# A change to a kernel

A Trainium2 kernel in Tile for eight cores. Each change is traced through the code before it is run; then its result is given, and at the end why.

## The inputs

From the reference program:

~~~python
D_MODEL = 1024
BATCH = 1
SEQ = 512
DEPTH = 1
CHUNK = 64
RET_HEADS = 8
RET_QK_DIM = 64
RET_V_DIM = 128
DSA_HEADS = 8
DSA_HEAD_DIM = 64
DSA_KV_LATENT = 128
IDX_HEADS = 8
IDX_DIM = 64
IDX_TOPK = 256
Q_BLOCK = 128
N_BUCKETS = 32
MAX_DISTANCE = 128
N_GROUPS = 4
EXPERTS_PER_GROUP = 4
N_EXPERTS = N_GROUPS * EXPERTS_PER_GROUP
EXPERT_FF = 256
EXPERT_TOPK = 2
MOE_BLOCK = 4096
ROPE_BASE = 10000.0
NORM_EPS = 1e-6
GN_EPS = 1e-5
IN_SPLITS = (RET_HEADS * RET_QK_DIM, RET_HEADS * RET_QK_DIM, RET_HEADS * RET_V_DIM, RET_HEADS * RET_V_DIM,
             DSA_HEADS * DSA_HEAD_DIM, DSA_KV_LATENT, IDX_HEADS * IDX_DIM, IDX_DIM, IDX_HEADS)
D_IN = sum(IN_SPLITS)
kernel_name = "chunk_causal_retention_dsa_hmoe_block"
_drawn_inputs = setup_float32
def setup_float32(seed: int = 0) -> dict:
    key = jax.random.key(0)
    ks = jax.random.split(key, 24)
    f = jnp.float32
    L, D = DEPTH, D_MODEL
    RV = RET_HEADS * RET_V_DIM
    DV = DSA_HEADS * DSA_HEAD_DIM
    def nrm(k, shape, scale):
        return jax.random.normal(k, shape, f) * scale
    def gain(k, shape):
        return 1.0 + 0.05 * jax.random.normal(k, shape, f)
    return {
        "x": nrm(ks[0], (BATCH, SEQ, D), 1.0),
        "c": nrm(ks[1], (BATCH, D), 1.0),
        "w_ada": nrm(ks[2], (L, D, 6 * D), 0.5 * D ** -0.5),
        "b_ada": nrm(ks[3], (L, 6 * D), 0.01),
        "norm_mix_g": gain(ks[4], (L, D)),
        "w_in": nrm(ks[5], (L, D, D_IN), D ** -0.5),
        "ret_gn_g": gain(ks[6], (L, RV)),
        "dsa_kv_norm_g": gain(ks[7], (L, DSA_KV_LATENT)),
        "w_dsa_kv_up": nrm(ks[8], (L, DSA_KV_LATENT, 2 * DSA_HEAD_DIM), DSA_KV_LATENT ** -0.5),
        "rel_bias": nrm(ks[9], (N_BUCKETS, DSA_HEADS), 0.5),
        "w_ret_out": nrm(ks[10], (L, RV, D), RV ** -0.5),
        "w_dsa_out": nrm(ks[11], (L, DV, D), DV ** -0.5),
        "w_gate": nrm(ks[12], (L, D, 2 * D), D ** -0.5),
        "b_gate": nrm(ks[13], (L, 2 * D), 0.01),
        "w_o": nrm(ks[14], (L, D, D), D ** -0.5),
        "norm_ffn_g": gain(ks[15], (L, D)),
        "w_group_router": nrm(ks[16], (L, D, N_GROUPS), D ** -0.5),
        "b_group_router": nrm(ks[17], (L, N_GROUPS), 0.01),
        "w_expert_router": nrm(ks[18], (L, D, N_EXPERTS), D ** -0.5),
        "b_expert_router": nrm(ks[19], (L, N_EXPERTS), 0.01),
        "w_exp_gate": nrm(ks[20], (L, N_EXPERTS, D, EXPERT_FF), D ** -0.5),
        "w_exp_up": nrm(ks[21], (L, N_EXPERTS, D, EXPERT_FF), D ** -0.5),
        "w_exp_down": nrm(ks[22], (L, N_EXPERTS, EXPERT_FF, D), EXPERT_FF ** -0.5),
        "norm_final_g": gain(ks[23], (D,)),
    }
def setup_float32(seed=0):
    import zlib
    import numpy as np
    out = dict(_drawn_inputs(seed))
    spreads = {}
    factors = {'b_ada': 4.94,
     'norm_mix_g': 3.725,
     'ret_gn_g': 8.0,
     'dsa_kv_norm_g': 8.0,
     'rel_bias': 4.734,
     'b_gate': 8.0,
     'norm_ffn_g': 3.402,
     'b_group_router': 8.0,
     'b_expert_router': 35.953}
    for name, (base, spread) in spreads.items():
        noise = np.random.default_rng([zlib.crc32(name.encode()), seed]).standard_normal(out[name].shape)
        drawn = base * np.exp(spread * noise) if base else spread * noise
        out[name] = __import__('jax').numpy.asarray(drawn.astype(out[name].dtype))
    for name, factor in factors.items():
        out[name] = (out[name] * factor).astype(out[name].dtype)
    return out
def setup_inputs():
    return {k: jnp.asarray(v).astype(jnp.bfloat16) for k, v in setup_float32(0).items()}
~~~

## The kernel

This version passes the check below. Parts that the changes do not touch are left out, as marked.

~~~python
import math
import ml_dtypes
import numpy as np
import concourse.bass as bass
from concourse import mybir
AF = mybir.ActivationFunctionType
ALU = mybir.AluOpType
AX = mybir.AxisListType
BF = mybir.dt.bfloat16
F16 = mybir.dt.float16
F32 = mybir.dt.float32
I16 = mybir.dt.int16
ALL = [list(range(8))]
RING = ("core_a", "core_b", "hbm")
NEG = -30000.0
NBIAS = 584
ROUNDS = 4
LEVELS = 5 ** ROUNDS
def input_shard_spec():
    return {
        "c": (None, RING),
        "w_ada": (None, RING, None),
        "w_gate": (None, None, RING),
        "b_gate": (None, RING),
        "ret_gn_g": (None, RING),
        "w_exp_gate": (None, RING, None, None),
        "w_exp_up": (None, RING, None, None),
        "w_exp_down": (None, RING, None, None),
    }
def _rel_bucket(rel):
    n = np.abs(rel)
    nf = np.maximum(n, 1).astype(np.float32)
    large = 8 + (np.log(nf / np.float32(8)) / np.float32(math.log(128 / 8)) * np.float32(8)).astype(np.int32)
    large = np.minimum(large, 15)
    return (rel > 0).astype(np.int32) * 16 + np.where(n < 8, n, large)
def _tables():
# ... lines 37 to 39 left out
    E = np.zeros((128, 4, 128))
# ... lines 41 to 74 left out
    cos, sin = np.tile(np.cos(ang), (2, 1)), np.tile(np.sin(ang), (2, 1))
# ... lines 76 to 84 left out
    t["iota"] = np.tile(np.arange(8), (128, 1))
# ... lines 86 to 102 left out
    for h in range(8):
        lg = np.log(1.0 - 2.0 ** (-5.0 - h))
# ... lines 105 to 107 left out
        cs[h, 64:, 0:512], cs[h, 64:, 512:1024] = cos * gk, sin * gk
        cs[h, :, 1152:] = np.exp(lg * 128 * np.arange(4))
    hot = np.zeros((8, 32, NBIAS))
    m = np.arange(NBIAS)
    for c in range(8):
        hot[c, _rel_bucket(m - 455 - 8 * c), m] = 1
    gsel = np.zeros((8, 16, 256))
    for c in range(8):
        for e in range(2):
            gsel[c, 2 * c + e, e * 128 : (e + 1) * 128] = 1
    bf = ml_dtypes.bfloat16
    return blob, cols, E.reshape(128, 512)[:64].astype(np.float32), idb, cs.astype(np.float16), hot.astype(bf), gsel.astype(np.float16), coef.astype(np.float32)
SHARE = dict(
    rl="C8", wa2="C8", w2="C8", ys="D8", wvgg="D8", wa1="G4", hfg="I4", wA="E20", wo="E20", wdo="B8",
    P="G4", hid="G4", sl="H4", PT="I4", hb="I4", sd="H4",
    hf="f2a", u32="f2a", mixa="f2a", hgf="f2b", xn="f2b", mixb="f2b", ht="f2b", u2f="f2c", junk="f2c", vf="f2c", vm="f2d", xoT="f2g", Ef="f2e", gb="f2e",
)
def kernel(tc, ins, outs):
    nc = tc.nc
    V, S, G, T, SP = nc.vector, nc.scalar, nc.gpsimd, nc.tensor, nc.sync
# ... lines 128 to 135 left out
    scr = nc.dram_tensor("bias_scr", [8, NBIAS], BF)
    x, out = ins["x"], outs[0]
    x2 = x.rearrange("b s d -> (b s) d")
    out2 = out.rearrange("b s d -> (b s) d")
# ... lines 140 to 142 left out
    with ExitStack() as es:
        sb = es.enter_context(tc.sbuf_pool(name="sb", bufs=1))
        pp = es.enter_context(tc.psum_pool(name="pp", bufs=4))
        def st(shape, dt, name):
            return sb.tile(shape, dt, name=name, tag=SHARE.get(name, name))
        def ps(shape, name, dt=F32, tag="ps"):
            return pp.tile(shape, dt, name=name, tag=tag)
        m1 = st([128, 16], F32, "m1"); m1g = st([128, 8, 16], F32, "m1g")
        m2 = st([128, 32], F32, "m2"); m2g = st([128, 8, 32], F32, "m2g")
        dq_s = st([128, 8, 64], F16, "dq_s"); dq_r = st([128, 8, 64], F16, "dq_r")
        ikx = st([128, 64], F32, "ikx"); ikg = st([128, 8, 64], F32, "ikg")
        lax = st([128, 64], F16, "lax"); lag = st([128, 8, 64], F16, "lag")
        uo = st([128, 2, 8, 64], F16, "uo"); uG = st([128, 8, 8, 64], F16, "uG")
        rt_s = st([128, 8, 64], F16, "rt_s"); rt_r = st([128, 8, 64], F16, "rt_r")
        gt_s = st([128, 8, 2, 64], F16, "gt_s"); gt_r = st([128, 8, 2, 64], F16, "gt_r")
        u2 = [st([128, 4, 64], BF, f"u2{i}") for i in range(2)]; ug = [st([128, 8, 4, 64], BF, f"ug{i}") for i in range(2)]
        gT = st([16, 64], F16, "gT"); gTg = st([16, 8, 64], F16, "gTg")
        PCS = ((0, 4), (4, 6), (6, 8))
        yr = [st([128, 8, b - a, 64], BF, f"yr{i}") for i, (a, b) in enumerate(PCS)]
        os_ = st([64, 1024], BF, "os_"); w13 = st([128, 2, 2, 8, 256], BF, "w13")
        og = w13[0:64].rearrange("p a b k f -> p (a b k f)").rearrange("p (r d) -> p r d", r=8)
        cc = es.enter_context(tc.collective(
            replica_groups=ALL,
            shared_outs=[t[:] for t in (m1g, m2g, ikg, lag, uG, rt_r, dq_r, gt_r, ug[0], ug[1], gTg, yr[0], yr[1], yr[2])] + [og],
            sems=16))
        sems = list(cc.sems)
        def gather(dst, src, i):
            inc = cc.remote_dma_broadcast_einops(dst, src, remote_sem=sems[i], repeat="R p f -> S p R f")
            cc.wait_inc(sems[i], inc, acquire=[dst])
        def a2a(dst, src, i):
            inc = cc.remote_dma_broadcast_einops(dst, src, remote_sem=sems[i], rearrange="R p S f -> S p R f")
            cc.wait_inc(sems[i], inc, acquire=[dst])
        def gate(ap):
            G.memset(ap, 0.0)
        es.enter_context(tc.manual_schedule())
        identb = st([128, 128], BF, "identb")
# ... lines 179 to 196 left out
        wdkv, wiq, wik, wiw = wA[:, :, 0:128], wA[:, :, 128:640], wA[:, :, 640:704], wA[:, :, 704:712]
        for k in range(8):
            SP.dma_start(wA[:, k], win[:, k, 3584:4296])
        Ef = st([64, 512], F32, "Ef")
# ... lines 201 to 203 left out
        SP.dma_start(blob[:, :nc2], blob_d[:, :nc2])
        def C(nm_):
            a, n = cols[nm_]
            return blob[:, a:a + n]
# ... lines 208 to 211 left out
        hot = st([32, NBIAS], BF, "hot")
# ... lines 213 to 231 left out
        V.memset(lo[:], 0.0)
        def heat(n):
            wps = ps([128, 256], "wps", tag="lg")
            for _ in range(n):
                T.matmul(wps[:], warm[:, 0:128], warm[:], start=True, stop=True)
# ... lines 237 to 251 left out
        junk = st([128, 1024], BF, "junk")
# ... lines 253 to 265 left out
        wikw = st([128, 8, 2, 64], BF, "wikw")
# ... lines 267 to 269 left out
        xoT = st([128, 8, 64], F32, "xoT")
        S.copy(xoT[:], xop[:])
        vT = st([128, 96], F32, "vT")
        V.tensor_copy(vT[:], vps[:])
        ident = st([128, 128], F16, "ident")
        S.copy(ident[:], identb[:])
        dg = st([64, 64], F32, "dg")
        V.tensor_scalar(dg[:], identf[0:64, 0:64], rstd[:], None, op0=ALU.mult)
        rb = ps([128, 64], "rb")
        T.matmul(rb[:], onesf[0:64, :], dg[:], start=True, stop=True)
        heat(11)
        mod1 = st([128, 2, 8], F32, "mod1")
        V.tensor_reduce(mod1[:].rearrange("p s k -> p (s k)"), m1g[:].rearrange("p r m -> p m r"), axis=AX.X, op=ALU.add)
        V.tensor_tensor(mod1[:].rearrange("p s k -> p (s k)"), mod1[:].rearrange("p s k -> p (s k)"), vT[:, 32:48], op=ALU.add)
        gs1 = st([128, 8], F32, "gs1")
        V.scalar_tensor_tensor(gs1[:], mod1[:, 1], 1.0, vT[:, 8:16], op0=ALU.add, op1=ALU.mult)
        xn = st([128, 8, 64], F32, "xn")
        u32 = st([128, 8, 64], F32, "u32")
        for a in range(2):
            ks = slice(4 * a, 4 * a + 4)
            V.tensor_tensor(xn[:, ks], xoT[:, ks], rb[:].unsqueeze(1).to_broadcast([128, 4, 64]), op=ALU.mult)
        for a in range(2):
            ks = slice(4 * a, 4 * a + 4)
            for k in range(4 * a, 4 * a + 4):
                V.tensor_scalar(u32[:, k], xn[:, k], gs1[:, k:k + 1], mod1[:, 0, k:k + 1], op0=ALU.mult, op1=ALU.add)
            S.copy(uo[:, 0, ks], u32[:, ks])
            if a:
                V.tensor_copy(wikw[:, 4:8], wik[:, 4:8].unsqueeze(2).to_broadcast([128, 4, 2, 64]))
            (V if a else G).tensor_tensor(uo[:, 1, ks], u32[:, ks], uo[:, 0, ks], op=ALU.subtract)
        ikp = ps([128, 64], "ikp")
        ikord = [(a, k) for a in range(2) for k in range(8)]
        for j, (a, k) in enumerate(ikord):
            T.matmul(ikp[:], wikw[:, k].rearrange("p a b -> p (a b)"), uo[:, a, k], start=(j == 0), stop=(j == 15))
        S.copy(ikx[:], ikp[:])
        gather(ikg[:], ikx[:], 1)
        gather(uG[:].rearrange("p r k q -> p r (k q)"), uo[:, 0].rearrange("p k q -> p (k q)"), 2)
        gate(blob[0:1, nc2:nc2 + 2])
        def loadw(dst, src, nk, wid):
            for k in range(nk):
                for c in range(0, wid, 512):
                    SP.dma_start(dst[:, k, c:c + 512], src[:, k, c:c + 512])
        ikf = ikg[:].rearrange("p c (j i) -> p j c i", j=8)
        iwp = ps([64, 8], "iwp")
        for a in range(2):
# ... lines 314 to 331 left out
        for a, b in ((0, 512), (512, NBIAS)):
            up = ps([8, b - a], f"up{a}", tag="lg")
            T.matmul(up[:], relb[:], hot[:, a:b], start=True, stop=True)
            ups.append(up)
        ubs = st([8, NBIAS], BF, "ubs")
        S.copy(ubs[:, 0:512], ups[0][:])
        S.copy(ubs[:, 512:], ups[1][:])
        wvgg = st([128, 8, 4, 128], BF, "wvgg")
        wvg = wvgg[:, :, 0:2]
        wg = wvgg[:, :, 2:4].rearrange("p k a b -> p k (a b)")
        SP.dma_start(blob[:, nc2:], blob_d[:, nc2:])
        for s in range(2):
            for k in range(0, 8, 2):
                SP.dma_start(wvg[:, k:k + 2, s], win[:, k:k + 2, 1024 + s * 1024:2048 + s * 1024].rearrange("p k (c d) -> p k c d", c=8)[:, :, bass.ds(pid, 1), :].rearrange("p k o d -> p k (o d)"))
            if not s:
                cs = st([128, 1156], F16, "cs")
                SP.dma_start(cs[:], cs_d[bass.ds(pid, 1)].rearrange("o p f -> p (o f)"))
                gam = st([128, 4], F32, "gam")
                SP.dma_start(scr[:, :], ubs[:])
        ush = st([128, 512], BF, "ush")
        sv = scr[:, :]
        for jj in range(2):
            SP.dma_start(ush[64 * jj:64 * jj + 64], bass.AP(tensor=sv.tensor, offset=64 * jj, ap=[[1, 8], [NBIAS, 8], [1, 512]]))
        for a, b in ((0, 2), (2, 4), (4, 6), (6, 8)):
            SP.dma_start(wg[:, a:b], ins["w_gate"].rearrange("l (k p) d -> p (l k) d", p=128)[:, a:b])
        wxm = st([128, 3, 8], F32, "wxm")
        V.tensor_tensor(wxm[:], wx[:, 1:4], C("hm").unsqueeze(1).to_broadcast([128, 3, 8]), op=ALU.mult)
        wcol = st([128, 3], F32, "wcol")
        V.tensor_reduce(wcol[:], wxm[:], axis=AX.X, op=ALU.add)
        for t in range(1, 4):
            V.tensor_scalar(wsel[:, t, t], C("hq").unsqueeze(1).to_broadcast([128, 2, 16]), wcol[:, t - 1:t], None, op0=ALU.mult)
        rl = st([128, 4, 512], F32, "rl")
        scp = ps([128, 512], "scp")
        def spm(t):
            W = 128 * (t + 1)
            sp_ = ps([128, W], f"sp{t}", tag="lg")
            T.matmul(sp_[:], iqbd[:, t].rearrange("p a b c -> p (a b c)"), ikf[:, 0:2 * (t + 1)], start=True, stop=True)
            if t % 2:
                S.activation(rl[:, t, :W], sp_[:], AF.Relu)
            else:
                V.tensor_scalar(rl[:, t, :W], sp_[:], 0.0, None, op0=ALU.max)
        def scm(t):
            W = 128 * (t + 1)
            T.matmul(scp[:, :W], wsel[:, t].rearrange("p a b c -> p (a b c)"), rl[:, t, :W], start=(t == 3), stop=(t == 1))
# ... lines 376 to 397 left out
        vf = st([128, 512], F32, "vf")
# ... lines 399 to 425 left out
        vm = st([128, 512], F32, "vm")
# ... lines 427 to 433 left out
        msk = st([128, 512], F16, "msk")
        V.tensor_scalar(msk[:], vf[:], th[:], NEG, op0=ALU.is_lt, op1=ALU.mult)
        E = C("Em")
        def uk(k):
            return uG[:, :, k]
        bgh = st([128, 2], F32, "bgh")
# ... lines 440 to 478 left out
        wo = st([128, 8, 1024], BF, "wo")
# ... lines 480 to 484 left out
        dvp = ps([128, 4, 128], "dvp")
# ... lines 486 to 491 left out
        for a in range(2):
            rp = ps([64, 512], f"rp{a}")
            T.matmul(rp[:], rsm[:, 2 * a], qc[:], start=True, stop=False)
            T.matmul(rp[:], rsm[:, 2 * a + 1], qs[:], start=False, stop=True)
            q_ = st([64, 512], F16, f"qkT{a}")
            S.copy(q_[:], rp[:])
            qkT.append(q_)
        rvp = ps([128, 4, 128], "rvp", tag="lg")
        for t in range(4):
            T.matmul(rvp[:, t], rvT[:, t * 128:(t + 1) * 128], C("cen"), start=True, stop=True)
        rv = st([128, 4, 4, 128], F16, "rv")
        S.copy(rv[:, 0], rvp[:])
        for par in range(2):
            pr = slice(par * 64, par * 64 + 64)
            S.copy(dqbd[pr, :, par], dq_r[pr].rearrange("p (m a) (t q) -> p a t m q", a=2, t=4)[:, par])
        gp_ = ps([128, 512], "gp_", tag="lg")
        for k in range(2):
            T.matmul(gp_[:], wvg[:, k, 1], uk(k), start=(k == 0), stop=False)
        sd = st([128, 4, 512], F16, "sd")
        for t in range(4):
            W = 512 - 128 * t
            rsp = ps([128, W], f"rsp{t}")
            T.matmul(rsp[:], qkT[1][:, t * 128:(t + 1) * 128], qkT[0][:, t * 128:], start=True, stop=True)
            S.copy(sd[:, t, :W], rsp[:])
            G.tensor_tensor(sd[:, t, 0:128], sd[:, t, 0:128], cs[:, 1024:1152], op=ALU.mult)
        for n in (2, 3):
            G.tensor_scalar(rv[:, n, 0:4 - n], rv[:, 0, 0:4 - n], gam[:, n:n + 1], None, op0=ALU.mult)
        S.activation(rv[:, 1, 0:3], rvp[:, 0:3], AF.Copy, scale=gam[:, 1:2])
        for k in range(2, 8):
            T.matmul(gp_[:], wvg[:, k, 1], uk(k), start=False, stop=(k == 7))
        v2 = st([128, 4, 128], F16, "v2")
        S.copy(v2[:], dvp[:])
        gth = st([128, 512], F16, "gth"); gf = st([128, 512], F16, "gf")
        S.activation(gth[:], gp_[:], AF.Tanh, scale=0.5)
        S.activation(gf[:], gp_[:], AF.Copy, scale=gnh[:])
        lgs = []
        for t in range(4):
            W = 128 * (t + 1)
            lg = ps([128, W], f"lg{t}", tag="lg")
            T.matmul(lg[:], dqbd[:, t].rearrange("p a b c -> p (a b c)"), dkT[:, :W], start=True, stop=False)
            T.matmul(lg[:], C("perm"), ush[:, 384 - 128 * t:384 - 128 * t + W], start=False, stop=False)
            if t == 0:
                T.matmul(lg[:], E[:, 0:128], C("neg0"), start=False, stop=True)
            lgs.append(lg)
        for t in (3, 2, 1):
            T.matmul(lgs[t][:], E[:, t * 128:(t + 1) * 128], msk[:, :128 * (t + 1)], start=False, stop=True)
        rop = ps([128, 4, 128], "rop")
        for m in range(4):
            for t in range(m + 1):
# ... lines 541 to 545 left out
        G.tensor_tensor(rmu[:, 1], rmu[:, 0], mhalf[:, 0:4], op=ALU.pow)
        gg0 = ps([128, 8, 64], "gg0")
        for k in range(8):
            T.matmul(gg0[:], wg[:, k, 0:128], uk(k), start=(k == 0), stop=(k == 7))
        gg1 = ps([128, 8, 64], "gg1")
        for k in range(3):
            T.matmul(gg1[:], wg[:, k, 128:256], uk(k), start=(k == 0), stop=False)
        P = st([128, 4, 512], F16, "P")
        nm = st([128, 4], F32, "nm"); sm = st([128, 4], F32, "sm"); ri = st([128, 4], F32, "ri")
        dgr = st([128, 4, 128], F16, "dgr")
        PT = st([128, 4, 4, 128], F16, "PT")
        rdg = st([128, 4, 128], F16, "rdg")
        onp = ps([128, 512], "onp")
        order = (3, 2, 1, 0)
        def rden(t):
            V.reciprocal(ri[:, t:t + 1], sm[:, t:t + 1])
            V.tensor_scalar(dgr[:, t], ident[:], ri[:, t:t + 1], None, op0=ALU.mult)
        for t in order:
            W = 128 * (t + 1)
# ... lines 565 to 568 left out
        on = st([128, 4, 128], F16, "on")
        S.copy(on[:], rop[:])
        op_ = ps([128, 4, 2, 4, 16], "op_")
        def trp(t):
            ptp = ps([128, t + 1, 128], f"ptp{t}", tag="lg")
            for k in range(t + 1):
                T.matmul(ptp[:, k], P[:, t, k * 128:(k + 1) * 128], dgr[:, t], start=True, stop=True)
            (S.copy if t in (3, 1) else V.tensor_copy)(PT[:, t, 0:t + 1], ptp[:])
        def pv(t):
            for k in range(t + 1):
                T.matmul(op_[:, t].rearrange("p a b c -> p (a b c)"), v2[:, k], PT[:, t, k], start=(k == 0), stop=(k == t))
        for t in order:
            rden(t)
        trp(3)
        trp(2)
        for m in range(4):
            V.tensor_scalar(rdg[:, m], ident[:], rmu[:, 1, m:m + 1], None, op0=ALU.mult)
        for k in range(3, 8):
            T.matmul(gg1[:], wg[:, k, 128:256], uk(k), start=False, stop=(k == 7))
        trp(1)
        trp(0)
        for m in range(4):
            T.matmul(onp[:, m * 128:(m + 1) * 128], on[:, m], rdg[:, m], start=True, stop=True)
        V.tensor_tensor(rt_s[:].rearrange("p c (j i) -> p j c i", j=8), onp[:].rearrange("p (j c i) -> p j c i", j=8, c=8),
                        sg[:].rearrange("p (c j i) -> p j c i", j=8, c=8), op=ALU.mult)
        a2a(rt_r[:], rt_s[:], 4)
        S.activation(gt_s[:, :, 0], gg0[:], AF.Tanh, bias=bgh[:, 0:1], scale=0.5)
        S.activation(gt_s[:, :, 1], gg1[:], AF.Tanh, bias=bgh[:, 1:2], scale=0.5)
        a2a(gt_r[:].rearrange("p r m q -> p r (m q)"), gt_s[:].rearrange("p r m q -> p r (m q)"), 5)
        for t in order:
            pv(t)
        mps2 = ps([128, 32, 2], "mps2")
        for m in range(32):
            T.matmul(mps2[:, m], wa2[:, m * 128:(m + 1) * 128], scT[:], start=True, stop=True)
        odT = st([128, 4, 4, 16], F16, "odT")
        for par in range(2):
            pr = slice(par * 64, par * 64 + 64)
            S.copy(odT[pr].rearrange("p m t q -> p t m q"), op_[pr, :, par])
        m2t = st([128, 32, 2], F32, "m2t")
        S.copy(m2t[:], mps2[:])
        G.tensor_tensor(m2[:], m2t[:, :, 0], m2t[:, :, 1], op=ALU.add)
        gather(m2g[:], m2[:], 6)
        ydp = ps([128, 8, 64], "ydp")
        for d in range(8):
            for k in range(4):
                T.matmul(ydp[:, d], wdo[:, k, d * 128:(d + 1) * 128], odT[:, k].rearrange("p a b -> p (a b)"), start=(k == 0), stop=(k == 3))
        yrp = ps([128, 8, 64], "yrp")
# ... lines 616 to 618 left out
        SP.dma_start(wrt[:, :, 0:4], ins["w_group_router"].rearrange("l (k p) d -> p (l k) d", p=128))
        SP.dma_start(wrt[:, :, 4:20], ins["w_expert_router"].rearrange("l (k p) d -> p (l k) d", p=128))
        brt = st([1, 20], BF, "brt")
        SP.dma_start(brt[:, 0:4], ins["b_group_router"][:, :])
        SP.dma_start(brt[:, 4:20], ins["b_expert_router"][:, :])
        gsel = st([16, 256], F16, "gsel")
        SP.dma_start(gsel[:], gsel_d[bass.ds(pid, 1)].rearrange("o b m -> b (o m)"))
        w1, w3 = w13[:, 0], w13[:, 1]
        gfin = st([64, 1024], BF, "gfin")
        gfa = ins["norm_final_g"][:]
        w2 = st([128, 2, 2, 1024], BF, "w2")
        for e in range(2):
            for a, b in ((0, 2), (2, 4), (4, 6), (6, 8)):
                SP.dma_start(w1[:, e, a:b], ins["w_exp_gate"][0, e].rearrange("(k p) f -> p k f", p=128)[:, a:b])
            for a, b in ((0, 2), (2, 4), (4, 6), (6, 8)):
                SP.dma_start(w3[:, e, a:b], ins["w_exp_up"][0, e].rearrange("(k p) f -> p k f", p=128)[:, a:b])
        for e in range(2):
            for f in range(2):
                for a in (0, 512):
                    SP.dma_start(w2[:, e, f, a:a + 512], ins["w_exp_down"][0, e, f * 128:(f + 1) * 128, a:a + 512])
        SP.dma_start(gfin[:], bass.AP(tensor=gfa.tensor, offset=0, ap=[[0, 64], [1, 1024]]))
        gv = gt_r[:].rearrange("p r m q -> p (r m) q")
        mixa = st([128, 8, 64], F32, "mixa")
        mixb = st([128, 8, 64], F32, "mixb")
        mix = st([128, 8, 64], F16, "mix")
        V.scalar_tensor_tensor(mixb[:], gv[:, 8:16], 1.0, ydp[:], op0=ALU.add, op1=ALU.mult)
        mod2 = st([128, 4, 8], F32, "mod2")
        m2f = mod2[:].rearrange("p s k -> p (s k)")
        V.tensor_reduce(m2f, m2g[:].rearrange("p r m -> p m r"), axis=AX.X, op=ALU.add)
        V.tensor_tensor(m2f, m2f, vT[:, 48:80], op=ALU.add)
        g1h = st([128, 8], F32, "g1h")
        V.tensor_scalar(g1h[:], mod2[:, 0], 0.5, None, op0=ALU.mult)
        gs2 = st([128, 8], F32, "gs2")
        V.scalar_tensor_tensor(gs2[:], mod2[:, 2], 1.0, vT[:, 16:24], op0=ALU.add, op1=ALU.mult)
        for a in range(2):
            ks = slice(4 * a, 4 * a + 4)
            V.scalar_tensor_tensor(mixa[:, ks], gv[:, ks], 1.0, yrp[:, ks], op0=ALU.add, op1=ALU.mult)
            V.tensor_tensor(mix[:, ks], mixa[:, ks], mixb[:, ks], op=ALU.add)
        aop = ps([128, 8, 64], "aop")
        for a in range(2):
            for d in range(8):
                for k in range(4 * a, 4 * a + 4):
                    T.matmul(aop[:, d], wo[:, k, d * 128:(d + 1) * 128], mix[:, k], start=(d == 0 and k == 0), stop=(d == 7 and k == 7))
        heat(8)
        h = st([128, 8, 64], F32, "h")
        sq = st([128, 8, 64], BF, "sq")
        hg = st([128, 8, 64], F32, "hg")
        sp2 = ps([64, 1], "ssp2")
        for a in range(2):
            ks = slice(4 * a, 4 * a + 4)
            for k in range(4 * a, 4 * a + 4):
                V.scalar_tensor_tensor(h[:, k], aop[:, k], g1h[:, k:k + 1], xoT[:, k], op0=ALU.mult, op1=ALU.add)
            S.activation(sq[:, ks], h[:, ks], AF.Square)
            for k in range(4 * a, 4 * a + 4):
                T.matmul(sp2[:], sq[:, k], C("ones")[:, 0:1], start=(k == 0), stop=(k == 7))
        V.tensor_tensor(hg[:], h[:], gs2[:].unsqueeze(2).to_broadcast([128, 8, 64]), op=ALU.mult)
        heat(7)
        mse = st([64, 2], F32, "mse")
        S.activation(mse[:, 0:1], sp2[:], AF.Copy, bias=1e-6, scale=1.0 / 1024)
        G.tensor_tensor(mse[:, 1:2], mse[:, 0:1], mhalf[0:64, 0:1], op=ALU.pow)
        dgx = st([64, 64], F32, "dgx")
        V.tensor_scalar(dgx[:], identf[0:64, 0:64], mse[:, 1:2], None, op0=ALU.mult)
        rbx = ps([128, 64], "rbx")
        T.matmul(rbx[:], onesf[0:64, :], dgx[:], start=True, stop=True)
        u2f = st([128, 8, 64], F32, "u2f")
        for a in range(2):
            ks = slice(4 * a, 4 * a + 4)
            V.tensor_tensor(hg[:, ks], hg[:, ks], rbx[:].unsqueeze(1).to_broadcast([128, 4, 64]), op=ALU.mult)
            V.tensor_tensor(u2[a][:], hg[:, ks], mod2[:, 1, ks].unsqueeze(2).to_broadcast([128, 4, 64]), op=ALU.add)
            gather(ug[a][:].rearrange("p r k q -> p r (k q)"), u2[a][:].rearrange("p k q -> p (k q)"), 7 + 5 * a)
        V.tensor_tensor(u2f[:], hg[:], mod2[:, 1].unsqueeze(2).to_broadcast([128, 8, 64]), op=ALU.add)
        g2d = st([128, 8, 128], F16, "g2d")
        h16 = st([128, 8, 64], F16, "h16")
        heat(14)
        wrf = st([128, 8, 20], F32, "wrf")
        G.tensor_copy(wrf[:], wrt[:])
# ... lines 695 to 697 left out
        hps = [ps([64, (b - a) * 128], f"hps{i}") for i, (a, b) in enumerate(PCS)]
        hid = st([128, 4, 512], BF, "hid")
        gb = st([128, 2, 512], BF, "gb")
        sl = st([128, 4, 512], BF, "sl")
        hb = st([128, 4, 512], BF, "hb")
        gts = st([64, 16], F16, "gts")
        def router():
            rp_ = ps([64, 20], "rp_")
            for k in range(8):
                T.matmul(rp_[:], u2f[:, k], wrf[:, k], start=(k == 0), stop=False)
            T.matmul(rp_[:], onesf[0:1, 0:64], brf[:], start=False, stop=True)
            gl = st([64, 20], F32, "gl")
            V.tensor_copy(gl[:], rp_[:])
            gmx = st([64, 1], F32, "gmx")
            V.tensor_reduce(gmx[:], gl[:, 0:4], axis=AX.X, op=ALU.max, negate=True)
            ge = st([64, 4], F32, "ge"); gse = st([64, 1], F32, "gse"); gpr = st([64, 1], F32, "gpr")
            S.activation(ge[:], gl[:, 0:4], AF.Exp, bias=gmx[:], accum_out=gse[:])
            gm = st([64, 4], F32, "gm")
            V.tensor_scalar(gm[:], gl[:, 0:4], gmx[:], 0.0, op0=ALU.add, op1=ALU.is_lt)
            el = st([64, 4, 4], F32, "el")
            V.scalar_tensor_tensor(el[:], gm[:].unsqueeze(2).to_broadcast([64, 4, 4]), -1e30, gl[:, 4:20].rearrange("p (a b) -> p a b", a=4), op0=ALU.mult, op1=ALU.add)
            t8 = st([64, 8], F32, "t8")
            V.max(t8[:], el[:].rearrange("p a b -> p (a b)"))
            nv1 = st([64, 1], F32, "nv1")
            V.tensor_scalar(nv1[:], t8[:, 0:1], -1.0, None, op0=ALU.mult)
            ee = st([64, 16], F32, "ee")
            S.activation(ee[:], el[:].rearrange("p a b -> p (a b)"), AF.Exp, bias=nv1[:])
            ew = st([64, 16], F32, "ew"); es1 = st([64, 1], F32, "es1")
            V.scalar_tensor_tensor(ew[:], el[:].rearrange("p a b -> p (a b)"), t8[:, 1:2], ee[:], op0=ALU.is_ge, op1=ALU.mult, accum_out=es1[:])
            V.tensor_tensor(gpr[:], es1[:], gse[:], op=ALU.mult)
            V.reciprocal(gpr[:], gpr[:])
            V.tensor_scalar(gts[:], ew[:], gpr[:], None, op0=ALU.mult)
        pabs = {}
        def mm(i, w, ks):
            e, f = i // 2, i % 2
            if 0 in ks:
                pabs[i, w] = ps([128, 512], f"p{w}{i}", tag="lg")
            for k in ks:
                T.matmul(pabs[i, w][:], (w1, w3)[w][:, e, k, f * 128:(f + 1) * 128], ug[k // 4][:, :, k % 4], start=(k == 0), stop=(k == 7))
        for ks in (range(0, 4), range(4, 8)):
            for i in range(2):
                for w in range(2):
                    mm(i, w, ks)
                    if ks[0] == 0 and i == 0 and w == 1:
                        router()
                    if ks[0] == 0 and i == 1 and w == 1:
                        gtp = ps([16, 64], "gtp", F16)
                        T.transpose(gtp[:], gts[:], ident[0:64, 0:64])
                        V.tensor_copy(gT[:], gtp[:])
                        gather(gTg[:], gT[:], 8)
        for k in range(8):
            G.tensor_scalar(g2d[:, k], ident[:], mod2[:, 3, k:k + 1], None, op0=ALU.mult)
        for i in range(4):
            e = i // 2
            if i >= 2:
                for w in range(2):
                    mm(i, w, range(8))
            S.activation(sl[:, i], pabs[i, 0][:], AF.Silu)
            V.tensor_tensor(hb[:, i], pabs[i, 1][:], sl[:, i], op=ALU.mult)
            if i == 1:
                for e2 in range(2):
                    gbp = ps([128, 512], f"gbp{e2}")
                    T.matmul(gbp[:], gsel[:, e2 * 128:(e2 + 1) * 128], gTg[:].rearrange("p r q -> p (r q)"), start=True, stop=True)
                    S.copy(gb[:, e2], gbp[:])
                V.tensor_tensor(hid[:, 0], hb[:, 0], gb[:, 0], op=ALU.mult)
            if i >= 1:
                V.tensor_tensor(hid[:, i], hb[:, i], gb[:, e], op=ALU.mult)
        for i, (a, b) in enumerate(PCS):
            for k in range(a, b):
                T.matmul(hps[i][:, (k - a) * 128:(k - a + 1) * 128], h16[:, k], ident[:], start=(k == a), stop=False)
        yst = st([128, 4096], BF, "ys")
        for i, (a, b) in enumerate(PCS):
            yv = yst[:, 512 * a:512 * b].rearrange("p (r k q) -> p r k q", r=8, q=64)
            for d in range(a, b):
                yp = ps([128, 8, 64], f"yp{d}", tag="lg")
                for f in range(4):
                    T.matmul(yp[:].rearrange("p a b -> p (a b)"), w2[:, f // 2, f % 2, d * 128:(d + 1) * 128], hid[:, f], start=(f == 0), stop=(f == 3))
                if d == 7:
                    S.copy(yv[:, 0:4, d - a], yp[:, 0:4])
                    V.tensor_copy(yv[:, 4:8, d - a], yp[:, 4:8])
                else:
                    (V.tensor_copy if d % 2 else S.copy)(yv[:, :, d - a], yp[:])
            a2a(yr[i][:].rearrange("p r k q -> p r (k q)"), yst[:, 512 * a:512 * b].rearrange("p (r f) -> p r f", r=8), (9, 10, 11)[i])
        hfg = st([64, 1024], F32, "hfg")
# ... lines 782 to 802 left out
~~~

## The check

Each version is built for the chip and then run in the instruction-level simulator with its race detector on. The run must end, and the outputs must be finite and agree with the reference within bounds. A version can fail by a data race, a semaphore race, a deadlock, NaN or inf, wrong values, a read of memory that it has not written, or a refusal by the build. The simulator fills memory that was never written with NaN and refuses most reads of bytes that still belong to an earlier tile. Tile gives a tile its slot at its first write; tiles of one tag take their slots in the order in which the code first writes them, while other ready work may be reordered; a deadlock over slots is found when the kernel is built.

## Change 1, to the kernel above

~~~diff
--- before.py
+++ after.py
@@ -120,7 +120,7 @@
 SHARE = dict(
     rl="C8", wa2="C8", w2="C8", ys="D8", wvgg="D8", wa1="G4", hfg="I4", wA="E20", wo="E20", wdo="B8",
     P="G4", hid="G4", sl="H4", PT="I4", hb="I4", sd="H4",
-    hf="f2a", u32="f2a", mixa="f2a", hgf="f2b", xn="f2b", mixb="f2b", ht="f2b", u2f="f2c", junk="f2c", vf="f2c", vm="f2d", xoT="f2g", Ef="f2e", gb="f2e",
+    hf="f2a", u32="f2a", mixa="f2a", hgf="f2b", xn="f2b", mixb="f2b", t1="f2a", t2x="f2b", rbg="f2d", u2f="f2c", junk="f2c", vf="f2c", vm="f2d", xoT="f2g", Ef="f2e", gb="f2e",
 )
 def kernel(tc, ins, outs):
     nc = tc.nc
@@ -155,6 +155,7 @@
         uo = st([128, 2, 8, 64], F16, "uo"); uG = st([128, 8, 8, 64], F16, "uG")
         rt_s = st([128, 8, 64], F16, "rt_s"); rt_r = st([128, 8, 64], F16, "rt_r")
         gt_s = st([128, 8, 2, 64], F16, "gt_s"); gt_r = st([128, 8, 2, 64], F16, "gt_r")
+        rbs = st([128, 64], F32, "rbs"); rbg = st([128, 8, 64], F32, "rbg")
         u2 = [st([128, 4, 64], BF, f"u2{i}") for i in range(2)]; ug = [st([128, 8, 4, 64], BF, f"ug{i}") for i in range(2)]
         gT = st([16, 64], F16, "gT"); gTg = st([16, 8, 64], F16, "gTg")
         PCS = ((0, 4), (4, 6), (6, 8))
@@ -163,8 +164,8 @@
         og = w13[0:64].rearrange("p a b k f -> p (a b k f)").rearrange("p (r d) -> p r d", r=8)
         cc = es.enter_context(tc.collective(
             replica_groups=ALL,
-            shared_outs=[t[:] for t in (m1g, m2g, ikg, lag, uG, rt_r, dq_r, gt_r, ug[0], ug[1], gTg, yr[0], yr[1], yr[2])] + [og],
-            sems=16))
+            shared_outs=[t[:] for t in (m1g, m2g, ikg, lag, uG, rt_r, dq_r, gt_r, ug[0], ug[1], rbg, gTg, yr[0], yr[1], yr[2])] + [og],
+            sems=17))
         sems = list(cc.sems)
         def gather(dst, src, i):
             inc = cc.remote_dma_broadcast_einops(dst, src, remote_sem=sems[i], repeat="R p f -> S p R f")
@@ -285,17 +286,24 @@
         V.scalar_tensor_tensor(gs1[:], mod1[:, 1], 1.0, vT[:, 8:16], op0=ALU.add, op1=ALU.mult)
         xn = st([128, 8, 64], F32, "xn")
         u32 = st([128, 8, 64], F32, "u32")
-        for a in range(2):
+        for a in (1, 0):
             ks = slice(4 * a, 4 * a + 4)
             V.tensor_tensor(xn[:, ks], xoT[:, ks], rb[:].unsqueeze(1).to_broadcast([128, 4, 64]), op=ALU.mult)
-        for a in range(2):
-            ks = slice(4 * a, 4 * a + 4)
-            for k in range(4 * a, 4 * a + 4):
-                V.tensor_scalar(u32[:, k], xn[:, k], gs1[:, k:k + 1], mod1[:, 0, k:k + 1], op0=ALU.mult, op1=ALU.add)
+        def modu(eng, ks, n):
+            eng.tensor_tensor(u32[:, ks], xn[:, ks], gs1[:, ks].unsqueeze(2).to_broadcast([128, n, 64]), op=ALU.mult)
+            eng.tensor_tensor(u32[:, ks], u32[:, ks], mod1[:, 0, ks].unsqueeze(2).to_broadcast([128, n, 64]), op=ALU.add)
+        def lohalf(eng, ks):
+            eng.tensor_tensor(uo[:, 1, ks], u32[:, ks], uo[:, 0, ks], op=ALU.subtract)
+        ka, kb, kc = slice(0, 4), slice(4, 6), slice(6, 8)
+        modu(G, kc, 2)
+        modu(V, ka, 4)
+        modu(V, kb, 2)
+        V.tensor_copy(wikw[:, 4:8], wik[:, 4:8].unsqueeze(2).to_broadcast([128, 4, 2, 64]))
+        for ks in (kc, ka, kb):
             S.copy(uo[:, 0, ks], u32[:, ks])
-            if a:
-                V.tensor_copy(wikw[:, 4:8], wik[:, 4:8].unsqueeze(2).to_broadcast([128, 4, 2, 64]))
-            (V if a else G).tensor_tensor(uo[:, 1, ks], u32[:, ks], uo[:, 0, ks], op=ALU.subtract)
+        lohalf(G, kc)
+        lohalf(V, ka)
+        lohalf(V, kb)
         ikp = ps([128, 64], "ikp")
         ikord = [(a, k) for a in range(2) for k in range(8)]
         for j, (a, k) in enumerate(ikord):
@@ -348,12 +356,12 @@
                 SP.dma_start(cs[:], cs_d[bass.ds(pid, 1)].rearrange("o p f -> p (o f)"))
                 gam = st([128, 4], F32, "gam")
                 SP.dma_start(scr[:, :], ubs[:])
+        for a, b in ((0, 2), (2, 4), (4, 6), (6, 8)):
+            SP.dma_start(wg[:, a:b], ins["w_gate"].rearrange("l (k p) d -> p (l k) d", p=128)[:, a:b])
         ush = st([128, 512], BF, "ush")
         sv = scr[:, :]
         for jj in range(2):
             SP.dma_start(ush[64 * jj:64 * jj + 64], bass.AP(tensor=sv.tensor, offset=64 * jj, ap=[[1, 8], [NBIAS, 8], [1, 512]]))
-        for a, b in ((0, 2), (2, 4), (4, 6), (6, 8)):
-            SP.dma_start(wg[:, a:b], ins["w_gate"].rearrange("l (k p) d -> p (l k) d", p=128)[:, a:b])
         wxm = st([128, 3, 8], F32, "wxm")
         V.tensor_tensor(wxm[:], wx[:, 1:4], C("hm").unsqueeze(1).to_broadcast([128, 3, 8]), op=ALU.mult)
         wcol = st([128, 3], F32, "wcol")
@@ -505,7 +513,7 @@
             pr = slice(par * 64, par * 64 + 64)
             S.copy(dqbd[pr, :, par], dq_r[pr].rearrange("p (m a) (t q) -> p a t m q", a=2, t=4)[:, par])
         gp_ = ps([128, 512], "gp_", tag="lg")
-        for k in range(2):
+        for k in range(4):
             T.matmul(gp_[:], wvg[:, k, 1], uk(k), start=(k == 0), stop=False)
         sd = st([128, 4, 512], F16, "sd")
         for t in range(4):
@@ -514,27 +522,29 @@
             T.matmul(rsp[:], qkT[1][:, t * 128:(t + 1) * 128], qkT[0][:, t * 128:], start=True, stop=True)
             S.copy(sd[:, t, :W], rsp[:])
             G.tensor_tensor(sd[:, t, 0:128], sd[:, t, 0:128], cs[:, 1024:1152], op=ALU.mult)
+            if t == 2:
+                for k in range(4, 8):
+                    T.matmul(gp_[:], wvg[:, k, 1], uk(k), start=False, stop=(k == 7))
         for n in (2, 3):
             G.tensor_scalar(rv[:, n, 0:4 - n], rv[:, 0, 0:4 - n], gam[:, n:n + 1], None, op0=ALU.mult)
         S.activation(rv[:, 1, 0:3], rvp[:, 0:3], AF.Copy, scale=gam[:, 1:2])
-        for k in range(2, 8):
-            T.matmul(gp_[:], wvg[:, k, 1], uk(k), start=False, stop=(k == 7))
-        v2 = st([128, 4, 128], F16, "v2")
-        S.copy(v2[:], dvp[:])
         gth = st([128, 512], F16, "gth"); gf = st([128, 512], F16, "gf")
         S.activation(gth[:], gp_[:], AF.Tanh, scale=0.5)
         S.activation(gf[:], gp_[:], AF.Copy, scale=gnh[:])
-        lgs = []
-        for t in range(4):
+        v2 = st([128, 4, 128], F16, "v2")
+        S.copy(v2[:], dvp[:])
+        lgs = {}
+        for t in (3, 2, 1, 0):
             W = 128 * (t + 1)
             lg = ps([128, W], f"lg{t}", tag="lg")
             T.matmul(lg[:], dqbd[:, t].rearrange("p a b c -> p (a b c)"), dkT[:, :W], start=True, stop=False)
             T.matmul(lg[:], C("perm"), ush[:, 384 - 128 * t:384 - 128 * t + W], start=False, stop=False)
             if t == 0:
                 T.matmul(lg[:], E[:, 0:128], C("neg0"), start=False, stop=True)
-            lgs.append(lg)
-        for t in (3, 2, 1):
-            T.matmul(lgs[t][:], E[:, t * 128:(t + 1) * 128], msk[:, :128 * (t + 1)], start=False, stop=True)
+            lgs[t] = lg
+            if t == 1:
+                for t2_ in (3, 2, 1):
+                    T.matmul(lgs[t2_][:], E[:, t2_ * 128:(t2_ + 1) * 128], msk[:, :128 * (t2_ + 1)], start=False, stop=True)
         rop = ps([128, 4, 128], "rop")
         for m in range(4):
             for t in range(m + 1):
@@ -580,6 +590,7 @@
         for t in order:
             rden(t)
         trp(3)
+        S.activation(gt_s[:, :, 0], gg0[:], AF.Tanh, bias=bgh[:, 0:1], scale=0.5)
         trp(2)
         for m in range(4):
             V.tensor_scalar(rdg[:, m], ident[:], rmu[:, 1, m:m + 1], None, op0=ALU.mult)
@@ -592,7 +603,6 @@
         V.tensor_tensor(rt_s[:].rearrange("p c (j i) -> p j c i", j=8), onp[:].rearrange("p (j c i) -> p j c i", j=8, c=8),
                         sg[:].rearrange("p (c j i) -> p j c i", j=8, c=8), op=ALU.mult)
         a2a(rt_r[:], rt_s[:], 4)
-        S.activation(gt_s[:, :, 0], gg0[:], AF.Tanh, bias=bgh[:, 0:1], scale=0.5)
         S.activation(gt_s[:, :, 1], gg1[:], AF.Tanh, bias=bgh[:, 1:2], scale=0.5)
         a2a(gt_r[:].rearrange("p r m q -> p r (m q)"), gt_s[:].rearrange("p r m q -> p r (m q)"), 5)
         for t in order:
@@ -632,16 +642,20 @@
                 SP.dma_start(w1[:, e, a:b], ins["w_exp_gate"][0, e].rearrange("(k p) f -> p k f", p=128)[:, a:b])
             for a, b in ((0, 2), (2, 4), (4, 6), (6, 8)):
                 SP.dma_start(w3[:, e, a:b], ins["w_exp_up"][0, e].rearrange("(k p) f -> p k f", p=128)[:, a:b])
-        for e in range(2):
-            for f in range(2):
-                for a in (0, 512):
-                    SP.dma_start(w2[:, e, f, a:a + 512], ins["w_exp_down"][0, e, f * 128:(f + 1) * 128, a:a + 512])
-        SP.dma_start(gfin[:], bass.AP(tensor=gfa.tensor, offset=0, ap=[[0, 64], [1, 1024]]))
         gv = gt_r[:].rearrange("p r m q -> p (r m) q")
         mixa = st([128, 8, 64], F32, "mixa")
         mixb = st([128, 8, 64], F32, "mixb")
         mix = st([128, 8, 64], F16, "mix")
         V.scalar_tensor_tensor(mixb[:], gv[:, 8:16], 1.0, ydp[:], op0=ALU.add, op1=ALU.mult)
+        for a in range(2):
+            ks = slice(4 * a, 4 * a + 4)
+            V.scalar_tensor_tensor(mixa[:, ks], gv[:, ks], 1.0, yrp[:, ks], op0=ALU.add, op1=ALU.mult)
+            V.tensor_tensor(mix[:, ks], mixa[:, ks], mixb[:, ks], op=ALU.add)
+        aop = [ps([128, 4, 64], f"aop{i}") for i in range(2)]
+        for a in range(2):
+            for d in range(8):
+                for k in range(4 * a, 4 * a + 4):
+                    T.matmul(aop[d // 4][:, d % 4], wo[:, k, d * 128:(d + 1) * 128], mix[:, k], start=(d % 4 == 0 and k == 0), stop=(d % 4 == 3 and k == 7))
         mod2 = st([128, 4, 8], F32, "mod2")
         m2f = mod2[:].rearrange("p s k -> p (s k)")
         V.tensor_reduce(m2f, m2g[:].rearrange("p r m -> p m r"), axis=AX.X, op=ALU.add)
@@ -650,16 +664,14 @@
         V.tensor_scalar(g1h[:], mod2[:, 0], 0.5, None, op0=ALU.mult)
         gs2 = st([128, 8], F32, "gs2")
         V.scalar_tensor_tensor(gs2[:], mod2[:, 2], 1.0, vT[:, 16:24], op0=ALU.add, op1=ALU.mult)
-        for a in range(2):
-            ks = slice(4 * a, 4 * a + 4)
-            V.scalar_tensor_tensor(mixa[:, ks], gv[:, ks], 1.0, yrp[:, ks], op0=ALU.add, op1=ALU.mult)
-            V.tensor_tensor(mix[:, ks], mixa[:, ks], mixb[:, ks], op=ALU.add)
-        aop = ps([128, 8, 64], "aop")
-        for a in range(2):
-            for d in range(8):
-                for k in range(4 * a, 4 * a + 4):
-                    T.matmul(aop[:, d], wo[:, k, d * 128:(d + 1) * 128], mix[:, k], start=(d == 0 and k == 0), stop=(d == 7 and k == 7))
-        heat(8)
+        shf = st([128, 8], F16, "shf")
+        V.tensor_copy(shf[:], mod2[:, 1])
+        cpp = ps([128, 8, 64], "cpp")
+        cst = st([128, 8], F32, "cst")
+        def cterm(e):
+            for i in range(4 * e, 4 * e + 4):
+                for k in range(8):
+                    T.matmul(cpp[:, i], (w1, w3)[i % 2][:, e, k, (i // 2 % 2) * 128:(i // 2 % 2 + 1) * 128], shf[:, k:k + 1].to_broadcast([128, 64]), start=(k == 0), stop=(k == 7))
         h = st([128, 8, 64], F32, "h")
         sq = st([128, 8, 64], BF, "sq")
         hg = st([128, 8, 64], F32, "hg")
@@ -667,12 +679,23 @@
         for a in range(2):
             ks = slice(4 * a, 4 * a + 4)
             for k in range(4 * a, 4 * a + 4):
-                V.scalar_tensor_tensor(h[:, k], aop[:, k], g1h[:, k:k + 1], xoT[:, k], op0=ALU.mult, op1=ALU.add)
+                V.scalar_tensor_tensor(h[:, k], aop[a][:, k - 4 * a], g1h[:, k:k + 1], xoT[:, k], op0=ALU.mult, op1=ALU.add)
             S.activation(sq[:, ks], h[:, ks], AF.Square)
+            V.tensor_tensor(u2[a][:], h[:, ks], gs2[:, ks].unsqueeze(2).to_broadcast([128, 4, 64]), op=ALU.mult)
+            gather(ug[a][:].rearrange("p r k q -> p r (k q)"), u2[a][:].rearrange("p k q -> p (k q)"), 7 + 5 * a)
+            if not a:
+                cterm(0)
             for k in range(4 * a, 4 * a + 4):
                 T.matmul(sp2[:], sq[:, k], C("ones")[:, 0:1], start=(k == 0), stop=(k == 7))
+        gate(w2[0:1, 0, 0, 0:2])
+        for e in range(2):
+            for f in range(2):
+                for a in (0, 512):
+                    SP.dma_start(w2[:, e, f, a:a + 512], ins["w_exp_down"][0, e, f * 128:(f + 1) * 128, a:a + 512])
+        SP.dma_start(gfin[:], bass.AP(tensor=gfa.tensor, offset=0, ap=[[0, 64], [1, 1024]]))
+        cterm(1)
+        S.copy(cst[:], cpp[:, :, 0])
         V.tensor_tensor(hg[:], h[:], gs2[:].unsqueeze(2).to_broadcast([128, 8, 64]), op=ALU.mult)
-        heat(7)
         mse = st([64, 2], F32, "mse")
         S.activation(mse[:, 0:1], sp2[:], AF.Copy, bias=1e-6, scale=1.0 / 1024)
         G.tensor_tensor(mse[:, 1:2], mse[:, 0:1], mhalf[0:64, 0:1], op=ALU.pow)
@@ -680,12 +703,11 @@
         V.tensor_scalar(dgx[:], identf[0:64, 0:64], mse[:, 1:2], None, op0=ALU.mult)
         rbx = ps([128, 64], "rbx")
         T.matmul(rbx[:], onesf[0:64, :], dgx[:], start=True, stop=True)
+        S.copy(rbs[:], rbx[:])
+        gather(rbg[:], rbs[:], 16)
+        rbf = rbg[:].rearrange("p r q -> p (r q)")
         u2f = st([128, 8, 64], F32, "u2f")
-        for a in range(2):
-            ks = slice(4 * a, 4 * a + 4)
-            V.tensor_tensor(hg[:, ks], hg[:, ks], rbx[:].unsqueeze(1).to_broadcast([128, 4, 64]), op=ALU.mult)
-            V.tensor_tensor(u2[a][:], hg[:, ks], mod2[:, 1, ks].unsqueeze(2).to_broadcast([128, 4, 64]), op=ALU.add)
-            gather(ug[a][:].rearrange("p r k q -> p r (k q)"), u2[a][:].rearrange("p k q -> p (k q)"), 7 + 5 * a)
+        V.tensor_tensor(hg[:], hg[:], rbx[:].unsqueeze(1).to_broadcast([128, 8, 64]), op=ALU.mult)
         V.tensor_tensor(u2f[:], hg[:], mod2[:, 1].unsqueeze(2).to_broadcast([128, 8, 64]), op=ALU.add)
         g2d = st([128, 8, 128], F16, "g2d")
         h16 = st([128, 8, 64], F16, "h16")
@@ -734,34 +756,38 @@
                 pabs[i, w] = ps([128, 512], f"p{w}{i}", tag="lg")
             for k in ks:
                 T.matmul(pabs[i, w][:], (w1, w3)[w][:, e, k, f * 128:(f + 1) * 128], ug[k // 4][:, :, k % 4], start=(k == 0), stop=(k == 7))
+        t1 = st([128, 512], F32, "t1"); t2x = st([128, 512], F32, "t2x")
+        for k in range(8):
+            G.tensor_scalar(g2d[:, k], ident[:], mod2[:, 3, k:k + 1], None, op0=ALU.mult)
         for ks in (range(0, 4), range(4, 8)):
             for i in range(2):
                 for w in range(2):
                     mm(i, w, ks)
-                    if ks[0] == 0 and i == 0 and w == 1:
-                        router()
-                    if ks[0] == 0 and i == 1 and w == 1:
-                        gtp = ps([16, 64], "gtp", F16)
-                        T.transpose(gtp[:], gts[:], ident[0:64, 0:64])
-                        V.tensor_copy(gT[:], gtp[:])
-                        gather(gTg[:], gT[:], 8)
-        for k in range(8):
-            G.tensor_scalar(g2d[:, k], ident[:], mod2[:, 3, k:k + 1], None, op0=ALU.mult)
+            if ks[0] == 0:
+                router()
         for i in range(4):
             e = i // 2
             if i >= 2:
                 for w in range(2):
                     mm(i, w, range(8))
-            S.activation(sl[:, i], pabs[i, 0][:], AF.Silu)
-            V.tensor_tensor(hb[:, i], pabs[i, 1][:], sl[:, i], op=ALU.mult)
-            if i == 1:
+            V.tensor_tensor(t1[:], pabs[i, 0][:], rbf, op=ALU.mult)
+            S.activation(sl[:, i], t1[:], AF.Silu, bias=cst[:, 2 * i:2 * i + 1])
+            V.tensor_tensor(t2x[:], pabs[i, 1][:], rbf, op=ALU.mult)
+            V.scalar_tensor_tensor(hb[:, i], t2x[:], cst[:, 2 * i + 1:2 * i + 2], sl[:, i], op0=ALU.add, op1=ALU.mult)
+            if i == 0:
+                gtp = ps([16, 64], "gtp", F16)
+                T.transpose(gtp[:], gts[:], ident[0:64, 0:64])
+                V.tensor_copy(gT[:], gtp[:])
+                gather(gTg[:], gT[:], 8)
+            if i == 2:
                 for e2 in range(2):
                     gbp = ps([128, 512], f"gbp{e2}")
                     T.matmul(gbp[:], gsel[:, e2 * 128:(e2 + 1) * 128], gTg[:].rearrange("p r q -> p (r q)"), start=True, stop=True)
                     S.copy(gb[:, e2], gbp[:])
-                V.tensor_tensor(hid[:, 0], hb[:, 0], gb[:, 0], op=ALU.mult)
-            if i >= 1:
-                V.tensor_tensor(hid[:, i], hb[:, i], gb[:, e], op=ALU.mult)
+                for j in range(2):
+                    V.tensor_tensor(hid[:, j], hb[:, j], gb[:, 0], op=ALU.mult)
+            if i >= 2:
+                V.tensor_tensor(hid[:, i], hb[:, i], gb[:, 1], op=ALU.mult)
         for i, (a, b) in enumerate(PCS):
             for k in range(a, b):
                 T.matmul(hps[i][:, (k - a) * 128:(k - a + 1) * 128], h16[:, k], ident[:], start=(k == a), stop=False)
~~~

### Trace

1. The diff, hunk by hunk.
 - SHARE: `ht` leaves f2b; `t1` joins f2a, `t2x` f2b, `rbg` f2d (with `vm`).
 - New `rbs`, `rbg`; `rbg` in `shared_outs`; sems 16 to 17.
 - Modulation: u32 and uo in chunks 0:4, 4:6, 6:8 on V and G; the wikw copy moves.
 - The w_gate loads go ahead of ush.
 - gp_ matmuls split 0:4 and 4:8; v2 copy later.
 - lg tiles in order 3,2,1,0, kept in a dict; mask matmuls inside the loop.
 - Tanh of gg0 moves up.
 - w2 and gfin loads move behind a gate; mix and aop precede mod2; aop becomes two banks.
 - New shf, cpp, cst, cterm; heats removed; u2 sent unnormalised.
 - rbs copied and gathered on semaphore 16.
 - MoE: g2d earlier, t1/t2x scaling, gtp at i=0, gb at i=2.

2. Modulation. `modu(G, kc, 2)` writes u32 6:8, V writes 0:4 and 4:6: eight columns covered. xn is written for a=1, then a=0, so all eight exist first. `S.copy(uo[:, 0, ks], u32[:, ks])` runs for all three chunks, and `lohalf` follows each. G touches only SBUF. The ikp matmuls read uo and wikw after these writes, and gather 2 reads only uo[:,0]. Values match the old form.

3. DMA move. scr is still written by `SP.dma_start(scr[:, :], ubs[:])` before ush reads it. The Trainium skill's DMA page says two DMAs on one queue are not ordered, so a completion wait is needed; Tile derives it from the same scr write and read, and the moved loads touch wvgg only. No wait disappears.

4. gp_ and lg slots. Order in tag lg: rvp, gp_, lg3, lg2, lg1, lg0, four slots. lg1 needs rvp free: its last reader is `S.activation(rv[:, 1, 0:3]...`. lg0 needs gp_ free: gth and gf. Could S be stuck behind v2? dvp is finished earlier on PE, and gp_ ends at t==2, before rsp3. In tag ps, dvp plus three rsp fill four; rsp3 takes a slot freed by an sd copy, which precedes gth on S. No cycle. For lg3, lg2, lg1 the mask matmul comes after both earlier matmuls, stop on it; lg0 closes with neg0. The later lines 565 to 568 are left out; a dict indexed by t serves the visible uses.

5. Tanh of gg0 sits after trp(3) on S; gg0 finished before `onp`. bgh is written earlier. Half 1 stays put, and a2a 5 reads both after. Closed.

6. aop. For bank 0, start only at d=0,k=0; d=1..3 find cleared bits and overwrite; a=1 accumulates; stop at d=3,k=7. Bank 1 starts at d=4,k=0. One start per bank, one of the two idioms that the PSUM page of the Trainium skill gives for groups open at once in one bank × quadrant. h for a=0 reads aop[0][:, k], for a=1 aop[1][:, k-4]. Right.

7. ps slots there: ydp, yrp, aop0, aop1 fill four. cpp's first write in cterm(0) waits for ydp or yrp, freed by mixb and mixa on V, both before aop's operands. sp2 takes the other. rbx then needs an aop slot, freed by h. PE order aop, cterm(0), sp2, sp2, cterm(1), rbx needs nothing later. No cycle.

8. cterm. i = 4e+2f+w; `(w1, w3)[i % 2]`, f = i//2%2: e=0 gives 0..3, e=1 gives 4..7. cst[:, 2i] and 2i+1 with i=2e+f match. cpp is 8·64·4 = 2048 bytes, one bank. Each of its eight groups starts at k=0, clearing bits of the bank; does that spoil an earlier group? Earlier groups are complete and data is not cleared. sp2 is in another bank. Stationary bf16 with fp16 moving is the pairing of wo and mix. w1 and w3 are loaded before; shf is copied from mod2.

9. Algebra. (h·gs2·r + shift)·W = r·(h·gs2·W) + shift·W: t1 = p·rbf, bias cst, and `(t2x + cst) * sl`. rbf flattens (r q), the order of `ug[..][:, :, k % 4]`. rbx holds the token's factor on all 128 partitions. u2f still receives the normalised hg, so the router is unchanged. bf16 rounding before scaling has the same relative size.

10. Gate on w2: G memsets two elements, the DMA overwrites them later, so a write-write order is made. The C8 slot follows wa2, last read by mps2. SP waits on G, and G's earlier work does not wait on w2. w2 is first read at yp. Closed.

11. MoE slots: p00, p10, p01, p11 hold four lg slots. i=0 reads of p00 and p10 by V free them for i=2; i=1 does it for i=3. router runs before and its V work needs rp_ and the two Exp results of S. gtp, gbp take ps slots before hps is first written. gts precedes the transpose; gTg is read at i=2; hid 0 and 1 take gb 0, hid 2 and 3 gb 1. t1 follows mixa in f2a, t2x follows mixb in f2b; hf and hgf follow if they come in the left-out tail. Each t1 reuse waits for its Silu reader.

12. rbg in vm's slot: 8·64·4 = 2048 bytes, as vm. Can a peer write rbg while this core still reads vm? A peer's rbs needs its sp2, thus h, g1h, mod2 and m2g from every core. This core's m2 comes from mps2, issued on PE after pv; the Trainium skill says matmuls complete in program order. pv needs PT, hence P and the masked lg, hence msk, made from th. Lines 427 to 433 are left out; if th closes vm's use there, the chain covers it. vm is not printed later.

13. Does listing rbg in `shared_outs` count as a write ahead of vm? The stated rule gives the slot at first write, which is gather 16, after vm. If entry claimed it, vm would wait for ever; no printed line shows that. Index 16 is the last of 17 semaphores and is used once.

14. Space: rbs 256 bytes, cst 32, shf 16; ht is not visible. Growth is small.

15. Weighing: no printed line yields a fault. The riskiest access is the remote write into rbg over vm's bytes, closed by the dependence through `gather(m2g[:], m2[:], 6)` behind `pv(t)`. The remaining doubt is that collective buffer sharing a tag. The forecast is a pass.

Verdict before the run: it passes the check (chance of passing: 70 in 100).

### Result

The version deadlocked.

~~~text
concourse.bass_interp.DeadlockException: Deadlock detected!
Tile vm_567 (needed by I-568, InstTensorScalarPtr from kernel.py::435) is waiting for a slot of tag 'f2d' of pool 'sb' (bufs=1); all of that tag's slots are held by rbg_117.
If the tiles on a line above must be live at the same time, raise bufs= for their tag or give some of them another tag.
Core 0, ins I-569, InstStreamShuffle from kernel.py::436 deadlocked waiting for instruction I-568, InstTensorScalarPtr from kernel.py::435 to start in instruction I-569
Core 0, ins I-570, InstMax from kernel.py::437 deadlocked waiting for instruction I-568, InstTensorScalarPtr from kernel.py::435 to complete in instruction I-570
Core 0, ins I-570, InstMax from kernel.py::437 deadlocked waiting for instruction I-569, InstStreamShuffle from kernel.py::436 to start in instruction I-570
Core 0, ins I-571, InstTensorTensor from kernel.py::438 deadlocked waiting for instruction I-569, InstStreamShuffle from kernel.py::436 to complete in instruction I-571
Core 0, ins I-571, InstTensorTensor from kernel.py::438 deadlocked waiting for instruction I-570, InstMax from kernel.py::437 to start in instruction I-571
Core 0, ins I-572, InstTensorScalarPtr from kernel.py::439 deadlocked waiting for instruction I-571, InstTensorTensor from kernel.py::438 to complete in instruction I-572
Core 0, ins I-573, InstTensorScalarPtr from kernel.py::440 deadlocked waiting for instruction I-572, InstTensorScalarPtr from kernel.py::439 to complete in instruction I-573
Core 0, ins I-574, InstTensorScalarPtr from kernel.py::441 deadlocked waiting for instruction I-573, InstTensorScalarPtr from kernel.py::440 to complete in instruction I-574
Core 0, ins I-574, InstTensorScalarPtr from kernel.py::441 deadlocked waiting for instruction I-570, InstMax from kernel.py::437 to complete in instruction I-574
Core 0, ins I-576, InstTensorScalarPtr from kernel.py::4
~~~

## Trying a fix

Step 13 of the trace named this doubt and settled it the wrong way. `vm_567` needs the one slot of tag f2d, which `rbg_117` already holds. `rbg[:]` is listed in `shared_outs`, so the buffer is held from the collective's entry, before gather 16 writes it. `rbg="f2d"` set this off. `vm` must leave that tag.

~~~diff
--- before.py
+++ after.py
@@ -121,5 +121,5 @@
     rl="C8", wa2="C8", w2="C8", ys="D8", wvgg="D8", wa1="G4", hfg="I4", wA="E20", wo="E20", wdo="B8",
     P="G4", hid="G4", sl="H4", PT="I4", hb="I4", sd="H4",
-    hf="f2a", u32="f2a", mixa="f2a", hgf="f2b", xn="f2b", mixb="f2b", t1="f2a", t2x="f2b", rbg="f2d", u2f="f2c", junk="f2c", vf="f2c", vm="f2d", xoT="f2g", Ef="f2e", gb="f2e",
+    hf="f2a", u32="f2a", mixa="f2a", hgf="f2b", xn="f2b", mixb="f2b", t1="f2a", t2x="f2b", rbg="f2d", u2f="f2c", junk="f2c", vf="f2c", vm="f2a", xoT="f2g", Ef="f2e", gb="f2e",
 )
 def kernel(tc, ins, outs):
~~~

`rbg` keeps f2d alone, and `vm` takes f2a between `u32`, last visibly read by `lohalf`, and `mixa`. All are 2048 bytes per partition, so no space is added. The new risk is a left-out reader of `vm` after `mixa`, or of `u32` after `vm`; both look unlikely, as `vm` likely serves only the threshold. A fault behind the deadlock, in the new scaling or the gate on `w2`, remains possible. A pass is more likely. Chance of passing: 75 in 100.

The patched version passed the check.

The run confirms that with `vm` out of f2d the build finds an order and the outputs agree, in simulation only, not on a chip. The patch cures the cycle, adds no space and keeps the whole change; no single hunk is proven alone. `vm` now waits for the readers of `u32`, and `mixa` for those of `vm`. The try guessed at left-out lines for the last readers of `u32` and `vm`, and did not mention `hf`, also in f2a.

## Why change 1 failed

The rule that decides the case is that a tag with `bufs=1` has one slot, and an SBUF buffer in `shared_outs` that is not written earlier holds its slot from the collective's entry. The first half is in the code. The second half rests on the message together with the code: the `tc.collective(...)` call is the only printed use of rbg ahead of vm. The last readers of rbg are the `rbf` multiplies in the MoE loop, which lie behind `msk`. `msk` reads `th`, which is made in left-out lines; that these lines need vm is inferred from the chain of waits in the message.

Before the change vm was alone in f2d among the entries of SHARE, and no buffer in `shared_outs` had an entry there.

On a chip. The build stops while the instructions are being ordered, so no program exists and nothing reaches a chip.

The trace in hindsight. Step 13 raised the right question, worked out that "vm would wait for ever", and then closed with "no printed line shows that", taking gather 16 as rbg's first write. The printed code pointed the other way: the collective is entered with rbg's access pattern before any f2d tile is written. Of the tiles in that list, rbg is the only one with an entry in SHARE.

Step 12 built a chain through `m2g` to show that peers write after vm's use. That chain concerns data order and cannot help when rbg already holds the slot. Step 15 named the right place as the remaining doubt but forecast a pass. The patched version keeps rbg in f2d and moves vm away, and it passes.

To carry over. When a buffer handed to a collective's `shared_outs` is given a shared tag with `bufs=1`, take its slot as held from the collective's entry, and check whether any other tile of that tag must be written after that entry and before the buffer's last read.
